# A change to a kernel

A Trainium2 kernel in raw Bass for eight cores. Each change is traced through the code before it is run; then its result is given, and at the end why.

## The inputs

From the reference program:

~~~python
D_MODEL = 1024
BATCH = 1
SEQ = 512
DEPTH = 1
N_META = 16
MLA_HEADS = 8
QK_NOPE_DIM = 128
QK_ROPE_DIM = 64
V_HEAD_DIM = 128
Q_LORA_RANK = 384
KV_LORA_RANK = 256
ROPE_THETA = 10000.0
Q_BLOCK = 128
SOFTMAX_SCALE = (QK_NOPE_DIM + QK_ROPE_DIM) ** -0.5
D_ATTN = MLA_HEADS * V_HEAD_DIM
SSM_HEADS = 16
SSM_HEAD_DIM = 64
SSM_GROUPS = 2
HEADS_PER_GROUP = SSM_HEADS // SSM_GROUPS
SSM_STATE = 128
SSM_CONV = 4
CHUNK = 128
D_SSM = SSM_HEADS * SSM_HEAD_DIM
D_XBC = D_SSM + 2 * SSM_GROUPS * SSM_STATE
D_MIX = D_ATTN + D_SSM
D_FF = 2816
FFN_CONV = 3
EPS = 1e-6
IN_SPLITS = (Q_LORA_RANK, KV_LORA_RANK, QK_ROPE_DIM, D_SSM, D_XBC, SSM_HEADS)
D_IN = sum(IN_SPLITS)
kernel_name = 'hymba_mla_ssd_convffn_layer'
_drawn_inputs = setup_inputs
def setup_inputs(seed: int = 0) -> dict:
    key = jax.random.key(seed)
    ks = jax.random.split(key, 26)
    f32 = jnp.float32
    def nrm(k, shape, scale):
        return scale * jax.random.normal(k, shape, f32)
    def gain(k, n):
        return 1.0 + 0.05 * jax.random.normal(k, (DEPTH, n), f32)
    dt0 = jnp.exp(jax.random.uniform(ks[17], (DEPTH, SSM_HEADS), f32, math.log(1e-3), math.log(1e-1)))
    return {
        'x': nrm(ks[0], (BATCH, SEQ, D_MODEL), 1.0),
        'meta_tokens': nrm(ks[1], (N_META, D_MODEL), 1.0),
        'norm_mix_pre': gain(ks[2], D_MODEL),
        'norm_mix_post': gain(ks[3], D_MODEL),
        'norm_ffn_pre': gain(ks[4], D_MODEL),
        'norm_ffn_post': gain(ks[5], D_MODEL),
        'w_in': nrm(ks[6], (DEPTH, D_MODEL, D_IN), D_MODEL ** -0.5),
        'q_a_norm': gain(ks[7], Q_LORA_RANK),
        'w_uq': nrm(ks[8], (DEPTH, Q_LORA_RANK, MLA_HEADS, QK_NOPE_DIM + QK_ROPE_DIM), Q_LORA_RANK ** -0.5),
        'kv_a_norm': gain(ks[9], KV_LORA_RANK),
        'w_ukv': nrm(ks[10], (DEPTH, KV_LORA_RANK, MLA_HEADS, QK_NOPE_DIM + V_HEAD_DIM), KV_LORA_RANK ** -0.5),
        'attn_out_norm': gain(ks[11], D_ATTN),
        'ssm_conv_w': nrm(ks[12], (DEPTH, SSM_CONV, D_XBC), SSM_CONV ** -0.5),
        'ssm_conv_b': nrm(ks[13], (DEPTH, D_XBC), 0.02),
        'ssm_dt_bias': dt0 + jnp.log(-jnp.expm1(-dt0)),
        'ssm_A_log': jnp.log(jax.random.uniform(ks[14], (DEPTH, SSM_HEADS), f32, 1.0, 16.0)),
        'ssm_D': 1.0 + 0.1 * jax.random.normal(ks[15], (DEPTH, SSM_HEADS), f32),
        'ssm_norm': gain(ks[16], D_SSM),
        'w_out': nrm(ks[18], (DEPTH, D_MIX, D_MODEL), D_MIX ** -0.5),
        'w_up': nrm(ks[19], (DEPTH, D_MODEL, 2 * D_FF), D_MODEL ** -0.5),
        'ffn_conv_w': nrm(ks[20], (DEPTH, FFN_CONV, 2 * D_FF), FFN_CONV ** -0.5),
        'ffn_conv_b': nrm(ks[21], (DEPTH, 2 * D_FF), 0.02),
        'w_down': nrm(ks[22], (DEPTH, D_FF, D_MODEL), D_FF ** -0.5),
    }
def setup_inputs(seed=0):
    import zlib
    import numpy as np
    out = dict(_drawn_inputs(seed))
    spreads = {}
    factors = {'ssm_conv_b': 3.247, 'ffn_conv_b': 3.312}
    for name, (base, spread) in spreads.items():
        noise = np.random.default_rng([zlib.crc32(name.encode()), seed]).standard_normal(out[name].shape)
        drawn = base * np.exp(spread * noise) if base else spread * noise
        out[name] = __import__('jax').numpy.asarray(drawn.astype(out[name].dtype))
    for name, factor in factors.items():
        out[name] = (out[name] * factor).astype(out[name].dtype)
    return out
~~~

## The kernel

This version passes the check below. Parts that the changes do not touch are left out, as marked.

~~~python
from contextlib import ExitStack
import concourse.bass as bass
import numpy as np
from concourse import mybir
F32 = mybir.dt.float32
F32R = mybir.dt.float32r
BF16 = mybir.dt.bfloat16
ALU = mybir.AluOpType
ACT = mybir.ActivationFunctionType
AX = mybir.AxisListType
P = 128
BANK = 512
CORES = 8
D, SEQ, META = 1024, 512, 16
TOK = META + SEQ
OWN = SEQ // CORES
HALO = 2
WIN = OWN + HALO
W0 = TOK - WIN
HALF = TOK // 2
KD = D // P
HEADS, NOPE, ROPE, DV = 8, 128, 64, 128
R_Q, R_KV = 384, 256
KQ, KKV = R_Q // P, R_KV // P
SCALE = float(NOPE + ROPE) ** -0.5
SH, SP, GROUPS, STATE, TAPS = 16, 64, 2, 128, 4
D_SSM = SH * SP
XT = D_SSM // P
HG = SH // GROUPS
GC = HG * SP
CT = XT + 2 * GROUPS
PAST = 4
KEYT = PAST + 1
D_FF, FTAPS = 2816, 3
KF = D_FF // P
CF = 2 * KF
UPC = KF // 2
ROWS = HEADS * WIN
RT = 5
RW = 106
CWIN = 70
EPS = 1e-6
NEG = -1e30
V_PRE = 0
V_QA = V_PRE + KD
V_KVA = V_QA + KQ
V_ATT = V_KVA + KKV
V_SN = V_ATT + HEADS
V_FF = V_SN + XT
V_CW = V_FF + KD
V_CB = V_CW + TAPS * CT
V_FW = V_CB + CT
V_FB = V_FW + FTAPS * CF
V_DTB = V_FB + CF
V_AL = V_DTB + 1
V_VALID = V_AL + 1
NV = V_VALID + PAST
STREAM = (
# ... lines 59 to 61 left out
    + [("B0", D, True), ("B1", D, True)]
    + [("C0", D, True), ("C1", D, True)]
    + [(f"uq{i}", min(2, 9 - 2 * i) * BANK, False) for i in range(5)]
    + [(f"uk{i}", 4 * R_KV, False) for i in range(2)]
    + [(f"z{k}", D, False) for k in range(KD)]
    + [(f"uv{i}", 4 * KKV * DV, False) for i in range(2)]
    + [(f"xs{m}", D, True) for m in range(XT)]
    + [(f"out{k}", D, False) for k in range(2 * KD)]
    + [(f"up{i}", D, False) for i in range(4 * UPC)]
    + [(f"dn{j}", D, False) for j in range(KF)]
)
AT = {name: i for i, (name, _, _) in enumerate(STREAM)}
SPLITS = [name for name, _, split in STREAM if split]
SPLIT_AT = {name: j for j, name in enumerate(SPLITS)}
SLOTS = 9
PARTS = 6
EXTRA = 14
FFN = AT["up0"]
LEAD = 4
def slot_at(i):
    if i < FFN:
        return i % SLOTS
    if i < FFN + EXTRA:
        return SLOTS + i - FFN
    turn = (i - FFN - EXTRA) % (SLOTS + EXTRA)
    return (FFN + turn) % SLOTS if turn < SLOTS else turn
def part_at(j):
    return j % PARTS
def before(place, i):
    return [b for b in range(i) if place(b) == place(i)]
def ahead(last, lead):
    last = min(last, len(SPLITS) - 1)
    return max(j for j in range(len(SPLITS)) if j <= last or AT[SPLITS[j]] <= AT[SPLITS[last]] + lead)
def layer(nc, x_t, x_win, weights, vectors, skip, gains, cos, sin, rope_win, score_mask, y_t):
    with ExitStack() as ctx:
        def sem(name):
            return ctx.enter_context(nc.semaphore(name))
        top = [(nc.sbuf_base + 63) // 64 * 64]
        def size(shape, dt):
            n = 4 if dt != BF16 else 2
            for s in shape[1:]:
                n *= s
            return n
        def fixed(name, shape, dt=F32):
            t = nc.alloc_sbuf_tensor_at(name, shape, dt, offset=top[0])
            top[0] += (size(shape, dt) + 63) // 64 * 64
            return t
        TB = 4 * TOK
# ... lines 110 to 115 left out
        after = fixed("after", [P, P])
# ... lines 117 to 154 left out
        POOL = 28
        def at(name, shape, off, dt=F32):
            assert off * TB + size(shape, dt) <= POOL * TB, name
            return nc.alloc_sbuf_tensor_at(name, shape, dt, offset=pool0 + int(off * TB))
# ... lines 159 to 193 left out
        mask32 = at("score_mask_32", [WIN, TOK], 23)
        attn_t = at("attn_t", [P, HEADS, WIN], 0)
        sq = [at(f"window_square_{i}", [P, KD, WIN], (1, 3)[i]) for i in range(2)]
        yg = at("y_gated", [P, XT, WIN], 2)
        ssm_t = at("ssm_t", [P, XT, WIN], 4)
        mix_n = at("mix_n", [P, KD, WIN], 1)
        x2g = at("x2_by_gain", [P, KD, WIN], 2)
        gain_b = at("gain_last", [P, D], 5)
        acs_mov = at("acs_moving", [WIN, SH, WIN], 0)
        dec = at("decay", [WIN, SH, WIN], 26)
        skip_d = at("skip_diagonal", [WIN, SH, WIN], 7)
        xs_tok = at("xs_tok", [WIN, D_SSM], 18)
        state = at("state", [P, D_SSM], 20)
        off = [o_x]
        def late(name, shape, dt=F32):
            t = nc.alloc_sbuf_tensor_at(name, shape, dt, offset=off[0])
            off[0] += (size(shape, dt) + 63) // 64 * 64
            assert off[0] <= o_x_end
            return t
# ... lines 213 to 232 left out
        ps = ctx.enter_context(nc.psum_tensor("ps", [P, 8, BANK], F32))
# ... lines 234 to 238 left out
        s_used = sem("block_multiplied")
# ... lines 240 to 259 left out
        s_kvhi, s_kvlo, s_kthi, s_ktlo = sem("kv_hi"), sem("kv_lo"), sem("kv_tok_hi"), sem("kv_tok_lo")
        s_plo = sem("probs_lo")
        s_S, s_max, s_exp, s_P, s_T, s_pt = (
            sem(n) for n in ("scores_ready", "max_ready", "exps_ready", "probs_ready", "probs_turned", "probs_t"))
        s_ztanh, s_zs = sem("z_tanh"), sem("z_silu")
        s_ol, s_olc = sem("o_lat_done"), sem("o_lat_copied")
        s_xg, s_gpost = sem("x_window_normed"), sem("gain_post")
        s_osq, s_ocopy, s_osum, s_oss, s_rat, s_at = (
            sem(n) for n in ("o_squared", "o_copied", "o_squares_added", "o_square_sums", "rstd_attn", "attn_t"))
        s_conv, s_tanh, s_silu = sem("conv_done"), sem("conv_tanh"), sem("silu_ready")
        s_bturn, s_btok = sem("b_turned"), sem("b_tok_ready")
        s_xturn, s_xw_tok, s_xdte, s_st = (
            sem(n) for n in ("xs_turned", "xs_tok_copied", "xs_weighted", "state_done"))
# ... lines 273 to 278 left out
        s_mixsq, s_mixss, s_ysq2, s_yb = (
            sem(n) for n in ("mix_squared", "mix_square_sums", "y_half_squared", "y_bias"))
# ... lines 281 to 285 left out
        def slot_of(name):
            return slot_at(AT[name]), len(before(slot_at, AT[name]))
        def landed(name):
            slot, n = slot_of(name)
            return s_land[slot], 16 * (n + 1)
        def used(name):
            return s_used, AT[name] + 1
        def block_of(name):
            return ring[slot_of(name)[0]][:, 0:STREAM[AT[name]][1]]
        def lower_of(name):
            return wlo[slot_of(name)[0]][:, 0:STREAM[AT[name]][1]]
        def pair(b, r=P, w=HALF):
            return ps[0:r, 2 * b:2 * b + 2, 0:w]
        def two(ap):
            return ap.rearrange("p (a b) -> p a b", a=2)
        def rows(r):
            return min(RW, ROWS - RW * r)
        def key_rows(t):
            return P if t < PAST else TOK - PAST * P
        WHOLE = ((0, HALF), (HALF, TOK))
        TILES = [("kd", 80, WHOLE), ("kv0", P, WHOLE), ("kv1", P, WHOLE), ("B0", P, WHOLE), ("B1", P, WHOLE),
                 ("C0", P, ((TOK - CWIN, TOK),)), ("C1", P, ((TOK - CWIN, TOK),))] + \
                [(f"xs{m}", P, WHOLE) for m in range(XT)]
        TILE = {name: n for n, (name, _, _) in enumerate(TILES)}
        CONVS = ["B0", "B1", "C0", "C1"] + [f"xs{m}" for m in range(XT)]
        CONV_CH = {"B0": XT, "B1": XT + 1, "C0": XT + 2, "C1": XT + 3} | {f"xs{m}": m for m in range(XT)}
        ST_SSQ, ST_RQ, ST_NM, ST_DEN, ST_RDEN, ST_LAST, ST_EPS = 0, 2, 4, 10, 16, 42, 60
        eps = stat[:, ST_EPS:ST_EPS + 1]
        def col(c, n=P):
            return stat[0:n, c:c + 1]
        block = ctx.enter_context(nc.Block())
        @block.sync
        def _(sp):
            def load(i):
                name, n, _ = STREAM[i]
                slot = slot_at(i)
                if before(slot_at, i):
                    sp.wait_ge(s_used, before(slot_at, i)[-1] + 1)
                sp.dma_start(ring[slot][:, 0:n], weights[name]).then_inc(s_land[slot], 16)
            sp.dma_start(vec[:, :], vectors).then_inc(s_vec, 16)
# ... lines 326 to 330 left out
            sp.dma_start(mask32[:, :], score_mask).then_inc(s_tab, 16)
            sp.dma_start(cos_t[:, :], cos).then_inc(s_tab, 16)
            sp.dma_start(sin_t[:, :], sin).then_inc(s_tab, 16)
            sp.dma_start(rope_q[:, :, :], rope_win).then_inc(s_tab, 16)
            sp.dma_start(skip_b[:, :], skip.broadcast_to([WIN, SH])).then_inc(s_tab, 16)
            sp.dma_start(gpost_rows[:, :], gains[0:1, :].rearrange("a (t p) -> (a t) p", p=P)).then_inc(s_tab, 16)
            for i in range(2, AT["out0"]):
                load(i)
            sp.wait_ge(*used("uv1"))
            for e in range(6):
                load(AT[f"up{e}"])
            sp.dma_start(gain_b[:, :], gains[1:2, :].broadcast_to([P, D])).then_inc(s_gain, 16)
            for i in range(AT["out0"], AT["out4"]):
                load(i)
            sp.wait_ge(s_M, 1)
            load(AT["up6"])
            for i in range(AT["out4"], AT["out8"]):
                load(i)
            sp.wait_ge(s_yps, GROUPS)
            for e in range(7, 10):
                load(AT[f"up{e}"])
            for i in range(AT["out8"], AT["up0"]):
                load(i)
            for e in range(10, EXTRA):
                load(AT[f"up{e}"])
            for i in range(AT[f"up{EXTRA}"], len(STREAM)):
                load(i)
            for half in range(2):
# ... lines 359 to 365 left out
            def step(ins):
                ins.then_inc(s_pool, 1)
                n[0] += 1
            def done():
                pool.wait_ge(s_pool, n[0])
# ... lines 371 to 399 left out
        def _(act):
            sc = nc.scalar
            n = [0]
            def step(ins):
                ins.then_inc(s_act, 1)
                n[0] += 1
            def done():
                act.wait_ge(s_act, n[0])
            made = [0]
            def upper_upto(last, lead=LEAD):
                while made[0] <= ahead(last, lead):
                    j = made[0]
                    made[0] += 1
                    w = STREAM[AT[SPLITS[j]]][1]
                    act.wait_ge(*landed(SPLITS[j]))
                    if before(part_at, j):
                        act.wait_ge(s_used, AT[SPLITS[before(part_at, j)[-1]]] + 1)
                    sc.activation(whi[part_at(j)][:, 0:w], block_of(SPLITS[j]), ACT.Copy).then_inc(s_hi, 1)
            def rstd(dst, src, scale, signal=None, r=P):
                step(sc.activation(dst, src, ACT.Ln, scale=scale, bias=eps[0:r]))
                done()
                ins = sc.activation(dst, dst, ACT.Exp, scale=-0.5)
                if signal is None:
                    step(ins)
                else:
                    ins.then_inc(signal, 1)
            def rstd_of_parts(dst, last, bias, bias_ready, squared, signal):
                act.wait_ge(*bias_ready)
                act.wait_ge(*squared)
                step(sc.activation(dst, last, ACT.Ln, scale=1.0 / D, bias=bias))
                done()
                sc.activation(dst, dst, ACT.Exp, scale=-0.5).then_inc(signal, 1)
# ... lines 432 to 489 left out
            def tanh_of(name, w=TOK):
                i = CONVS.index(name)
                act.wait_ge(s_conv, i + 1)
                if i:
                    act.wait_ge(s_silu, i)
                sc.activation(tanh_c[:, 0:w], conv[i % 2][:, 0:w], ACT.Tanh).then_inc(s_tanh, 1)
# ... lines 496 to 509 left out
            for b in range(2):
                act.wait_ge(*used(f"uq{2 * b + 2}"))
                sc.activation(q_rows[:, b * BANK:(b + 1) * BANK], ps[0:WIN, 4 + b, :], ACT.Copy).then_inc(s_qrc, 1)
            act.wait_ge(s_qturn, 1)
            sc.activation(two(qpe[:, :]), pair(3, ROPE), ACT.Copy).then_inc(s_uqc, 1)
            for b in range(2):
                act.wait_ge(s_qturn, b + 2)
                sc.activation(qnope[:, b * HALF:(b + 1) * HALF], ps[:, 4 + b, 0:HALF], ACT.Copy).then_inc(s_uqc, 1)
            tanh_of("C0", WIN)
            tanh_of("C1", WIN)
            act.wait_ge(*used("uk1"))
            sc.activation(two(qlat[:, 1, :]), pair(3), ACT.Copy).then_inc(s_qlc, 1)
            act.wait_ge(s_qlc, KKV)
            for ct in range(KKV):
# ... lines 524 to 527 left out
            def turned(r):
                act.wait_ge(s_T, r + 1)
                w = rows(r)
                step(sc.activation(probs_t[:, 0:PAST, RW * r:RW * r + w],
                                   ps[:, 4, 0:PAST * w].rearrange("p (t q) -> p t q", q=w), ACT.Copy))
                sc.activation(probs_t[0:TOK - PAST * P, PAST, RW * r:RW * r + w], ps[0:TOK - PAST * P, 5, 0:w],
                              ACT.Copy).then_inc(s_pt, 1)
            for r in range(RT + 1):
# ... lines 536 to 549 left out
                if r == 1:
                    act.wait_ge(s_kvtok, 1)
                    sc.activation(kv_tok_hi[:, 0:PAST, :], kv_tok[:, 0:PAST, :], ACT.Copy).then_inc(s_kthi, 1)
                    sc.activation(kv_tok_hi[0:TOK - PAST * P, PAST, :], kv_tok[0:TOK - PAST * P, PAST, :], ACT.Copy)\
                        .then_inc(s_kthi, 1)
            act.wait_ge(*used("z7"))
            sc.activation(zs[:, :, :].rearrange("p (a t) q -> p a (t q)", a=2), pair(3), ACT.Tanh, scale=0.5).then_inc(s_ztanh, 1)
            sc.preload_act_table_set("natural_log_exp_and_others")
            for ct in range(KKV):
                for h in range(2):
                    act.wait_ge(s_ol, 2 * ct + h + 1)
                    sc.activation(o_lat[:, ct, h * HALF:(h + 1) * HALF], ps[:, 2 * ct + h, 0:HALF], ACT.Copy)\
                        .then_inc(s_olc, 1)
            act.wait_ge(*used("uv1"))
            sc.activation(sq[0][:, :, :].rearrange("p (a h) q -> p a (h q)", a=2), pair(2), ACT.Square).then_inc(s_osq, 1)
            upper_upto(SPLIT_AT["xs3"], 0)
            act.wait_ge(s_oss, 1)
            step(sc.activation(rstd_w[:, 0, :], ps[:, 6, 0:WIN], ACT.Ln, scale=1.0 / D, bias=eps))
            done()
            sc.activation(rstd_w[:, 0, :], rstd_w[:, 0, :], ACT.Exp, scale=-0.5).then_inc(s_rat, 1)
            sc.preload_act_table(ACT.Tanh)
            def xs_copies(m):
                act.wait_ge(s_xturn, m + 1)
                sc.activation(xs_tok[:, m * P:(m + 1) * P], ps[0:WIN, 5, 0:P], ACT.Copy).then_inc(s_xw_tok, 1)
            def state_copy(d):
                act.wait_ge(s_st, d + 1)
                sc.activation(state[:, 2 * d * P:2 * (d + 1) * P], ps[:, 6, 0:2 * P], ACT.Copy).then_inc(s_stc, 1)
            def square_y(g):
                act.wait_ge(s_yg, g + 1)
                t = slice(4 * g, 4 * g + 4)
                sc.activation(sq[1][:, t, :], yg[:, t, :], ACT.Square).then_inc(s_ysq, 1)
            for m in range(XT + 2):
                if m < XT:
                    upper_upto(SPLIT_AT["xs0"] + min(XT - 1, m + 3), 0)
                    tanh_of(f"xs{m}")
                if m == 0:
                    act.wait_ge(s_bturn, 1)
                    sc.activation(b_tok[:, :, 0:STATE], ps[:, 4, :].rearrange("p (t c) -> p t c", c=P), ACT.Copy)\
                        .then_inc(s_btok, 1)
                    act.wait_ge(s_bturn, 2)
                    sc.activation(b_tok[:, :, STATE:], ps[:, 5, :].rearrange("p (t c) -> p t c", c=P), ACT.Copy)\
                        .then_inc(s_btok, 1)
                if 1 <= m <= XT:
                    xs_copies(m - 1)
                if m >= 3 and m % 2:
                    state_copy((m - 3) // 2)
                if m == XT - 1:
                    square_y(0)
            sc.preload_act_table_set("natural_log_exp_and_others")
            square_y(1)
            for g in range(GROUPS):
                act.wait_ge(s_yss, g + 1)
                step(sc.activation(rstd_w[:, g, :], ps[:, g, 0:WIN], ACT.Ln, scale=1.0 / GC, bias=eps))
                done()
                sc.activation(rstd_w[:, g, :], rstd_w[:, g, :], ACT.Exp, scale=-0.5).then_inc(s_ry, 1)
            act.wait_ge(*used(f"out{2 * KD - 1}"))
            for half in range(2):
                t = slice(4 * half, 4 * half + 4)
                sc.activation(sq[1][:, t, :].rearrange("p t q -> p (t q)"), ps[:, 2 + half, 0:4 * WIN], ACT.Square)\
                    .then_inc(s_mixsq, 1)
            act.wait_ge(s_mixss, 1)
            step(sc.activation(sums[:, :], ps[:, 4, 0:WIN], ACT.Ln, scale=1.0 / D, bias=eps))
            done()
            sc.activation(sums[:, :], sums[:, :], ACT.Exp, scale=-0.5).then_inc(s_rpost, 1)
            for half in range(2):
                t = slice(4 * half, 4 * half + 4)
                act.wait_ge(s_h1, half + 1)
                sc.activation(sq[1][:, t, :], h1[:, t, :], ACT.Square).then_inc(s_h1sq, 1)
            act.wait_ge(s_h1ss, 1)
            step(sc.activation(rstd_w[:, 0, :], ps[:, 5, 0:WIN], ACT.Ln, scale=1.0 / D, bias=eps))
# ... lines 620 to 622 left out
            def value_tap(b):
                act.wait_ge(*used(f"up{4 * b + 3}"))
                if b >= 2:
                    act.wait_ge(s_actf, b - 1)
                w, bias = V_FW + 2 * CF + KF + 2 * b, V_FB + KF + 2 * b
                sc.activation(cv[b % 2][:, 2, :], ps[:, 2 + b % 2, 2:2 + OWN], ACT.Identity, scale=vec[:, w:w + 1],
                              bias=vec[:, bias:bias + 1]).then_inc(s_vtap, 1)
# ... lines 630 to 638 left out
            done()
            act.wait_ge(*used(f"dn{KF - 1}"))
            for half in range(2):
                if half:
                    act.wait_ge(s_ygain, 1)
                sc.activation(junk[0:OWN, half * BANK:(half + 1) * BANK], ps[half * OWN:(half + 1) * OWN, half, :],
                              ACT.Square, accum_out=col(ST_LAST + half, OWN)).then_inc(s_ysq2, 1)
            rstd_of_parts(col(ST_LAST + 4, OWN), col(ST_LAST + 1, OWN), col(ST_LAST + 3, OWN), (s_yb, 1), (s_ysq2, 2),
                          s_rlast)
        @block.vector
        def _(dve):
            ve = nc.vector
            n = [0]
            def step(ins):
                ins.then_inc(s_dve, 1)
                n[0] += 1
            def done():
                dve.wait_ge(s_dve, n[0])
            made = [0]
            def lower_upto(last, lead=LEAD):
                while made[0] <= ahead(last, lead):
                    j = made[0]
                    made[0] += 1
                    w = STREAM[AT[SPLITS[j]]][1]
                    dve.wait_ge(s_hi, j + 1)
                    ve.tensor_tensor(lower_of(SPLITS[j]), block_of(SPLITS[j]),
                                     whi[part_at(j)][:, 0:w].bitcast(F32), ALU.subtract).then_inc(s_lo, 1)
            def bias_of(dst, src, squared, signal):
                dve.wait_ge(squared, 1)
                ve.tensor_scalar(dst, src, 1.0 / D, EPS, ALU.mult, ALU.add).then_inc(signal, 1)
            def heads(ap, e=SP):
                return ap.rearrange("p (h e) -> p h e", e=e)
            def over_l(ap):
                return ap.unsqueeze(2).broadcast_to([WIN, SH, WIN])
            def over_h(ap):
                return ap.unsqueeze(1).broadcast_to([WIN, SH, WIN])
# ... lines 675 to 722 left out
            def convolve(name):
                i, b = CONVS.index(name), CONVS.index(name) % 2
                c = CONV_CH[name]
                window = name[0] == "C"
                src = ps[:, 2 * (TILE[name] % 2), 0:CWIN] if window else pair(TILE[name] % 2)
                w, o = (WIN, CWIN - WIN - TAPS + 1) if window else (TOK, 0)
                dst = xpad[b][:, 0:CWIN] if window else two(xpad[b][:, TAPS - 1:TAPS - 1 + TOK])
                scale = rstd_b[:, TOK - CWIN:TOK] if window else two(rstd_b[:, :])
                if i >= 2:
                    dve.wait_ge(s_conv, i - 1)
                if window:
                    dve.wait_ge(s_cturn, int(name[1]) + 1)
                else:
                    dve.wait_ge(*used(name))
                ve.tensor_tensor(dst, src, scale, ALU.mult).then_inc(s_evac, 1)
                if name == "xs0":
                    step(ve.memset(xpad[b][:, 0:TAPS - 1], 0.0))
                    done()
                if name == "xs1":
                    step(ve.memset(xpad[b][:, 0:TAPS - 1], 0.0))
                    done()
                dve.wait_ge(s_evac, TILE[name] + 1)
                if i >= 2:
                    dve.wait_ge(s_silu, i - 1)
                if i - 2 >= CONVS.index("xs0"):
                    dve.wait_ge(s_xturn, i - 2 - CONVS.index("xs0") + 1)
                cvt = conv[b][:, 0:w]
                def tap(t):
                    return vech[:, t * CT + c:t * CT + c + 1]
                step(ve.tensor_scalar(cvt, xpad[b][:, o + TAPS - 1:o + TAPS - 1 + w], tap(TAPS - 1), tap(TAPS),
                                      ALU.mult, ALU.add))
                for t in range(TAPS - 1):
                    done()
                    ins = ve.scalar_tensor_tensor(cvt, xpad[b][:, o + t:o + t + w], tap(t), cvt, ALU.mult, ALU.add)
                    if t < TAPS - 2:
                        step(ins)
                    else:
                        ins.then_inc(s_conv, 1)
            def silu(name):
                i = CONVS.index(name)
                w = WIN if name[0] == "C" else TOK
                dst = {"B": b_t, "C": c_t}[name[0]][:, int(name[1]), :] if name[0] in "BC" else conv[i % 2][:, :]
                dve.wait_ge(s_tanh, i + 1)
                ve.scalar_tensor_tensor(dst, tanh_c[:, 0:w], 1.0, conv[i % 2][:, 0:w], ALU.add, ALU.mult)\
                    .then_inc(s_silu, 1)
# ... lines 768 to 786 left out
            def turned_by(table, half=None):
                t = rope_q[:, table, :] if half is None else rope_q[:, table, half]
                return t.unsqueeze(1).broadcast_to([WIN, HEADS, t.shape[-1]])
# ... lines 790 to 816 left out
            def probs_lower(r):
                dve.wait_ge(s_pt, r + 1)
                w, k = rows(r), TOK - PAST * P
                q = slice(RW * r, RW * r + w)
                ve.tensor_tensor(probs_lo[:, :, q], ps[:, 4, 0:PAST * w].rearrange("p (t q) -> p t q", q=w),
                                 probs_t[:, 0:PAST, q].bitcast(F32), ALU.subtract).then_inc(s_plo, 1)
                ve.tensor_tensor(probs_lo_end[:, q], ps[0:k, 5, 0:w], probs_t[0:k, PAST, q].bitcast(F32), ALU.subtract)\
                    .then_inc(s_plo, 1)
# ... lines 825 to 862 left out
            ve.scalar_tensor_tensor(zs[:, :, :].rearrange("p (a t) q -> p a (t q)", a=2),
                                    zs[:, :, :].rearrange("p (a t) q -> p a (t q)", a=2), 1.0, pair(3),
                                    ALU.add, ALU.mult).then_inc(s_zs, 1)
            dve.wait_ge(s_osq, 1)
            ve.tensor_tensor(attn_t[:, :, :].rearrange("p (a h) q -> p a h q", a=2),
                             pair(2).rearrange("p a (h q) -> p a h q", q=WIN),
                             vec[:, V_ATT:V_ATT + HEADS].rearrange("p (a h) -> p a h", a=2).unsqueeze(3)
                             .broadcast_to([P, 2, HEADS // 2, WIN]), ALU.mult).then_inc(s_ocopy, 1)
            ve.tensor_reduce(sums[:, :], sq[0][:, :, :].rearrange("p h q -> p q h"), AX.X, ALU.add).then_inc(s_osum, 1)
            lower_upto(SPLIT_AT["xs3"], 0)
            def over_tiles(ap, n):
                return ap.unsqueeze(1).broadcast_to([P, n, WIN])
            def gate_y(g):
                t = slice(4 * g, 4 * g + 4)
                dve.wait_ge(s_yps, g + 1)
                dve.wait_ge(s_zs, 1)
                ve.scalar_tensor_tensor(yg[:, t, :].rearrange("p t q -> p (t q)"), zs[:, t, :].rearrange("p t q -> p (t q)"),
                                        0.5, ps[:, 7 - g, 0:4 * WIN], ALU.mult, ALU.mult).then_inc(s_yg, 1)
            def weigh(m):
                dve.wait_ge(s_xturn, m + 1)
                if m >= 4:
                    dve.wait_ge(s_st, m // 2 - 1)
                w = w_st[:, :, 2 * m:2 * m + 2].unsqueeze(3).broadcast_to([P, PAST, 2, SP])
                ve.tensor_tensor(xdte[m // 2 % 2][:, :, m % 2 * P:(m % 2 + 1) * P].rearrange("p t (h e) -> p t h e", e=SP),
                                 ps[:, 4, :].rearrange("p (t h e) -> p t h e", h=2, e=SP), w, ALU.mult)\
                    .then_inc(s_xdte, 1)
            dve.wait_ge(s_wst, 1)
            for m in range(XT + 1):
                if m < XT:
                    lower_upto(SPLIT_AT["xs0"] + min(XT - 1, m + 3), 0)
                    convolve(f"xs{m}")
                    if m == 1:
                        dve.wait_ge(s_rat, 1)
                        dve.wait_ge(s_ocopy, 1)
                        ve.tensor_tensor(attn_t[:, :, :], attn_t[:, :, :], over_tiles(rstd_w[:, 0, :], HEADS), ALU.mult)\
                            .then_inc(s_at, 1)
                    silu(f"xs{m}")
                if m:
                    weigh(m - 1)
                if m == 3:
                    dve.wait_ge(s_cb, 1)
                    dve.wait_ge(s_dec2, 1)
                    ve.tensor_tensor(dec[:, :, :].rearrange("p (g h) l -> p g h l", g=GROUPS),
                                     dec[:, :, :].rearrange("p (g h) l -> p g h l", g=GROUPS),
                                     ps[0:WIN, 7, 0:GROUPS * WIN].rearrange("p (g l) -> p g l", l=WIN).unsqueeze(2)
                                     .broadcast_to([WIN, GROUPS, HG, WIN]), ALU.mult).then_inc(s_decm, 1)
                if m == 2:
                    ve.tensor_tensor(skip_d[:, :, :], over_h(ident[0:WIN, 0:WIN]), over_l(skip_b[:, :]), ALU.mult)\
                        .then_inc(s_skipd, 1)
                if m == 4:
                    dve.wait_ge(s_skipd, 1)
                    dve.wait_ge(s_decm, 1)
                    ve.tensor_tensor(dec[:, :, :], dec[:, :, :], skip_d[:, :, :], ALU.add).then_inc(s_M, 1)
                if m == XT - 1:
                    gate_y(0)
            gate_y(1)
            for g in range(GROUPS):
                t = slice(4 * g, 4 * g + 4)
                dve.wait_ge(s_ysq, g + 1)
                ve.tensor_tensor(yg[:, t, :], yg[:, t, :],
                                 vec[:, V_SN + 4 * g:V_SN + 4 * g + 4].unsqueeze(2).broadcast_to([P, 4, WIN]), ALU.mult)\
                    .then_inc(s_ygain0, 1)
            for g in range(GROUPS):
                t = slice(4 * g, 4 * g + 4)
                dve.wait_ge(s_ry, g + 1)
                dve.wait_ge(s_ygain0, g + 1)
                ve.tensor_tensor(ssm_t[:, t, :], yg[:, t, :], over_tiles(rstd_w[:, g, :], 4), ALU.mult).then_inc(s_ssm, 1)
            dve.wait_ge(s_gpost, 1)
            for half in range(2):
                t = slice(4 * half, 4 * half + 4)
                dve.wait_ge(s_mixsq, half + 1)
                step(ve.tensor_tensor(mix_n[:, t, :], ps[:, 2 + half, 0:4 * WIN].rearrange("p (t q) -> p t q", q=WIN),
                                      gpost[:, t].unsqueeze(2).broadcast_to([P, 4, WIN]), ALU.mult))
            dve.wait_ge(s_rpost, 1)
            done()
            for half in range(2):
                t = slice(4 * half, 4 * half + 4)
                step(ve.tensor_tensor(mix_n[:, t, :], mix_n[:, t, :], over_tiles(sums[:, :], 4), ALU.mult))
                done()
                ve.tensor_tensor(h1[:, t, :], mix_n[:, t, :], xw[:, t, :], ALU.add).then_inc(s_h1, 1)
            dve.wait_ge(s_h1, 2)
            step(ve.tensor_tensor(x2g[:, :, :], h1[:, :, :], vec[:, V_FF:V_FF + KD].unsqueeze(2).broadcast_to([P, KD, WIN]),
# ... lines 945 to 950 left out
            def ffn_chunk(b):
                dve.wait_ge(*used(f"up{4 * b + 3}"))
                if b >= 2:
                    dve.wait_ge(s_actf, b - 1)
# ... lines 955 to 976 left out
            def gate(b):
                dst, out = cv[b % 2], act[:, 2 * b:2 * b + 2, :]
                dve.wait_ge(s_fth, b + 1)
                dve.wait_ge(s_fconv, b + 1)
                step(ve.scalar_tensor_tensor(out, th[b % 2][:, :, :], 1.0, dst[:, 0:2, :], ALU.add, ALU.mult))
                done()
                ve.tensor_tensor(out, out, dst[:, 2:4, :], ALU.mult).then_inc(s_actf, 1)
            for b in range(UPC):
                ffn_chunk(b)
                gate(b)
            dve.wait_ge(*used(f"dn{KF - 1}"))
            dve.wait_ge(s_gain, 16)
            for half in (1, 0):
# ... lines 990 to 1001 left out
        def _(pe):
            mm = nc.tensor.matmul
            def split_ready(name):
                j = SPLIT_AT[name]
                pe.wait_ge(s_lo, j + 1)
                return whi[part_at(j)], lower_of(name)
            def turn(out_ap, in_ap, k):
                return nc.tensor.transpose(out_ap, in_ap, ident[0:k, 0:k])
# ... lines 1010 to 1023 left out
            def rows_by(outs, x_hi, x_lo, hi, lo, cols, first, last):
                for out, w in zip(outs, cols):
                    mm(out, x_hi, hi[:, w], start=first, stop=False)
                    mm(out, x_lo, hi[:, w], start=False, stop=False)
                    ins = mm(out, x_hi, lo[:, w], start=False, stop=last)
                return ins
            HALVES = (slice(0, BANK), slice(BANK, 2 * BANK))
# ... lines 1031 to 1143 left out
            def scores(r):
                q = slice(RW * r, RW * r + rows(r))
                for h, (c0, c1) in enumerate(WHOLE):
                    out = ps[0:rows(r), 2 * ((r + 1) % 2) + h, 0:HALF]
                    for ct in range(KKV):
                        mm(out, qlat_hi[:, ct, q], kv_hi[:, ct, c0:c1], start=ct == 0, stop=False)
                        mm(out, qlat_hi[:, ct, q], kv_lo[:, ct, c0:c1], start=False, stop=False)
                        mm(out, qlat_lo[:, ct, q], kv_hi[:, ct, c0:c1], start=False, stop=False)
                    mm(out, qpe[:, q], kpe_t[:, c0:c1], start=False, stop=False)
                    ins = mm(out, pick_bf[:, q], mask_bf[:, c0:c1], start=False, stop=True)
                ins.then_inc(s_S, 1)
            def turn_probs(r):
                w = rows(r)
                for t in range(KEYT):
                    k = key_rows(t)
                    out = ps[:, 4, t * w:(t + 1) * w] if t < PAST else ps[0:k, 5, 0:w]
                    ins = turn(out, probs[r % 2][0:w, t * P:t * P + k], w)
                ins.then_inc(s_T, 1)
            H = P // 2
            def by_channels(bank, w, moving, first, last):
                for t in range(KD):
                    for half in range(2):
                        w0 = t * P + half * H
                        ins = mm(ps[half * H:(half + 1) * H, bank + t // 4, t % 4 * WIN:(t % 4 + 1) * WIN], w[:, w0:w0 + H],
                                 moving, start=first and t % 4 == 0, stop=last and t % 4 == 3)
                return ins
            def z_cols(k):
                pe.wait_ge(*landed(f"z{k}"))
                by_channels(6, block_of(f"z{k}"), xg[:, k, :], k == 0, k == KD - 1).then_inc(s_used, 1)
# ... lines 1173 to 1215 left out
            for i in range(2):
# ... lines 1217 to 1219 left out
                for hh in range(4):
                    h = 4 * i + hh
                    for ct in range(KKV):
                        o = (hh * KKV + ct) * DV
                        for half in range(2):
                            ins = mm(ps[half * H:(half + 1) * H, 4 + i, hh * WIN:(hh + 1) * WIN], w[:, o + half * H:o + half * H + H],
                                     o_lat[:, ct, h * WIN:(h + 1) * WIN], start=ct == 0 and hh == 0,
                                     stop=ct == KKV - 1 and hh == 3)
                ins.then_inc(s_used, 1)
            def turn_values(m):
                pe.wait_ge(s_silu, CONVS.index(f"xs{m}") + 1)
                if m:
                    pe.wait_ge(s_xdte, m)
                    pe.wait_ge(s_xw_tok, m)
                else:
                    pe.wait_ge(s_btok, GROUPS)
                x = conv[CONVS.index(f"xs{m}") % 2]
                for t in range(PAST):
                    turn(ps[:, 4, t * P:(t + 1) * P], x[:, t * P:(t + 1) * P], P)
                turn(ps[0:WIN, 5, 0:P], x[:, win], P).then_inc(s_xturn, 1)
            def past_state(d):
                pe.wait_ge(s_xdte, 2 * d + 2)
                pe.wait_ge(*((s_stc, d) if d else (s_at, 1)))
                g = d // (XT // 2 // GROUPS)
                for t in range(PAST):
                    ins = mm(ps[:, 6, 0:2 * P], b_tok[:, t, g * STATE:(g + 1) * STATE], xdte[d % 2][:, t, :],
                             start=t == 0, stop=t == PAST - 1)
                ins.then_inc(s_st, 1)
            def out_cols(k, moving):
                pe.wait_ge(*landed(f"out{k}"))
                by_channels(2, block_of(f"out{k}"), moving, k == 0, k == 2 * KD - 1).then_inc(s_used, 1)
            def y_cols(g):
                pe.wait_ge(s_stc, (g + 1) * (XT // 2 // GROUPS))
                pe.wait_ge(s_M, 1)
                pe.wait_ge(s_ctw, 1)
                pe.wait_ge(s_xw_tok, (g + 1) * (XT // GROUPS))
                for t in range(4):
                    for part in range(2):
                        for half in range(2):
                            h = g * HG + 2 * t + half
                            out = ps[half * H:(half + 1) * H, 7 - g, t * WIN:(t + 1) * WIN]
                            if part == 0:
                                mm(out, state[:, h * SP:(h + 1) * SP], ctw[:, h, :], start=t == 0, stop=False)
                            else:
                                ins = mm(out, xs_tok[:, h * SP:(h + 1) * SP], dec[:, h, :], start=False, stop=t == 3)
                ins.then_inc(s_yps, 1)
            def y_sums(g):
                pe.wait_ge(s_ysq, g + 1)
                for t in range(4):
                    ins = mm(ps[:, g, 0:WIN], ones[:, :], sq[1][:, 4 * g + t, :], start=t == 0, stop=t == 3)
                ins.then_inc(s_yss, 1)
            for m in range(XT):
                if m < 2:
                    pe.wait_ge(s_olc, 2 * KKV)
                else:
                    pe.wait_ge(s_evac, TILE[f"xs{m}"] - 1)
                tile(f"xs{m}")
                if m == 0:
                    pe.wait_ge(s_osum, 1)
                    pe.wait_ge(s_zs, 1)
                    mm(ps[:, 6, 0:WIN], ones[:, :], sums[:, :], start=True, stop=True).then_inc(s_oss, 1)
                    pe.wait_ge(s_ocopy, 1)
                    for g in range(GROUPS):
                        for t in range(PAST):
                            ins = turn(ps[:, 4 + g, t * P:(t + 1) * P], b_t[:, g, t * P:(t + 1) * P], P)
                        ins.then_inc(s_bturn, 1)
                if m == 2:
                    pe.wait_ge(s_zs, 1)
                    for g in range(GROUPS):
                        ins = mm(ps[0:WIN, 7, g * WIN:(g + 1) * WIN], b_t[:, g, win], c_t[:, g, :], start=True, stop=True)
                    ins.then_inc(s_cb, 1)
                if m:
                    turn_values(m - 1)
                if m >= 3 and m % 2:
                    past_state((m - 3) // 2)
                if m == XT - 1:
                    y_cols(0)
            pe.wait_ge(s_at, 1)
            pe.wait_ge(s_evac, TILE["xs6"] + 1)
            for k in range(3):
                out_cols(k, attn_t[:, k, :])
            turn_values(XT - 1)
            for k in range(3, 5):
                out_cols(k, attn_t[:, k, :])
            past_state(XT // 2 - 1)
            out_cols(5, attn_t[:, 5, :])
            y_cols(1)
            pe.wait_ge(s_evac, TILE["xs7"] + 1)
            y_sums(0)
            out_cols(6, attn_t[:, 6, :])
            y_sums(1)
            out_cols(7, attn_t[:, 7, :])
            for k in range(KD):
                if k % 4 == 0:
                    pe.wait_ge(s_ssm, k // 4 + 1)
                out_cols(KD + k, ssm_t[:, k, :])
            def window_sums(bank, squared, signal):
                for t in range(KD):
                    if t % 4 == 0:
                        pe.wait_ge(squared, t // 4 + 1)
                    ins = mm(ps[:, bank, 0:WIN], ones[:, :], sq[1][:, t, :], start=t == 0, stop=t == KD - 1)
                ins.then_inc(signal, 1)
            window_sums(4, s_mixsq, s_mixss)
            window_sums(5, s_h1sq, s_h1ss)
            for c in range(UPC):
# ... lines 1325 to 1330 left out
                for i in range(4):
# ... lines 1332 to 1335 left out
                    for kk in range(2):
                        k = 2 * i + kk
                        for t in range(4):
                            for half in range(2):
                                w0 = kk * BANK + t * P + half * H
                                ins = mm(ps[half * H:(half + 1) * H, (6, 2)[t // 2] + c % 2, t % 2 * WIN:(t % 2 + 1) * WIN],
                                         w[:, w0:w0 + H], x2t[:, k, :], start=k == 0 and t % 2 == 0,
                                         stop=k == KD - 1 and t % 2 == 1)
                    ins.then_inc(s_used, 1)
            def down(j):
                pe.wait_ge(s_actf, j // 2 + 1)
                pe.wait_ge(*landed(f"dn{j}"))
                w = block_of(f"dn{j}")
                for half in range(2):
                    ins = mm(ps[half * OWN:(half + 1) * OWN, half, :], act[:, j, :], w[:, HALVES[half]], start=j == 0,
                             stop=j == KF - 1)
                ins.then_inc(s_used, 1)
            for j in range(KF):
                down(j)
def rope_tables(dim, theta=10000.0):
    f = np.float32
    inv = (f(theta) ** (-np.arange(0, dim, 2, dtype=f) / f(dim))).astype(f)
    ang = inv[:, None] * np.arange(TOK, dtype=f)[None, :]
    c, s = np.cos(ang).astype(f), np.sin(ang).astype(f)
    return np.concatenate([c, c]), np.concatenate([-s, s])
def columns(v):
    return np.ascontiguousarray(v).reshape(-1, P).T
def k_tiles(w):
    return w.reshape(w.shape[0] // P, P, w.shape[1]).transpose(1, 0, 2)
# ... lines 1365 to 1399 left out
def kernel(x, meta_tokens, norm_mix_pre, norm_mix_post, norm_ffn_pre, norm_ffn_post, w_in, q_a_norm, w_uq, kv_a_norm,
# ... lines 1401 to 1439 left out
    dram = {name: nc.dram_tensor(name, a.shape, F32, kind="ExternalInput").ap() for name, a in maps[0].items()}
    y = nc.dram_tensor("y_own_d", (OWN, D), F32, kind="ExternalOutput").ap()
# ... lines 1442 to 1446 left out
~~~

## The check

Each version is built for the chip and then run in the instruction-level simulator with its race detector on. The run must end, and the outputs must be finite and agree with the reference within bounds. A version can fail by a data race, a semaphore race, a deadlock, NaN or inf, wrong values, a read of memory that it has not written, or a refusal by the build. The simulator fills memory that was never written with NaN and refuses most reads of bytes that still belong to an earlier tile.

## Change 1, to the kernel above

~~~diff
--- before.py
+++ after.py
@@ -65,8 +65,12 @@
     + [(f"uk{i}", 4 * R_KV, False) for i in range(2)]
     + [(f"z{k}", D, False) for k in range(KD)]
     + [(f"uv{i}", 4 * KKV * DV, False) for i in range(2)]
-    + [(f"xs{m}", D, True) for m in range(XT)]
-    + [(f"out{k}", D, False) for k in range(2 * KD)]
+    + [(f"xs{m}", D, True) for m in range(3)]
+    + [(f"out{k}", D, False) for k in range(4)]
+    + [("xs3", D, True)]
+    + [(f"out{k}", D, False) for k in range(4, KD)]
+    + [(f"xs{m}", D, True) for m in range(4, XT)]
+    + [(f"out{k}", D, False) for k in range(KD, 2 * KD)]
     + [(f"up{i}", D, False) for i in range(4 * UPC)]
     + [(f"dn{j}", D, False) for j in range(KF)]
 )
@@ -197,6 +201,7 @@
         yg = at("y_gated", [P, XT, WIN], 2)
         ssm_t = at("ssm_t", [P, XT, WIN], 4)
         mix_n = at("mix_n", [P, KD, WIN], 1)
+        mix_a = at("mix_of_attention", [P, KD, WIN], 11)
         x2g = at("x2_by_gain", [P, KD, WIN], 2)
         gain_b = at("gain_last", [P, D], 5)
         acs_mov = at("acs_moving", [WIN, SH, WIN], 0)
@@ -263,6 +268,7 @@
             sem(n) for n in ("scores_ready", "max_ready", "exps_ready", "probs_ready", "probs_turned", "probs_t"))
         s_ztanh, s_zs = sem("z_tanh"), sem("z_silu")
         s_ol, s_olc = sem("o_lat_done"), sem("o_lat_copied")
+        s_mixac, s_mixt = sem("mix_attention_copied"), sem("mix_added")
         s_xg, s_gpost = sem("x_window_normed"), sem("gain_post")
         s_osq, s_ocopy, s_osum, s_oss, s_rat, s_at = (
             sem(n) for n in ("o_squared", "o_copied", "o_squares_added", "o_square_sums", "rstd_attn", "attn_t"))
@@ -334,22 +340,22 @@
             sp.dma_start(rope_q[:, :, :], rope_win).then_inc(s_tab, 16)
             sp.dma_start(skip_b[:, :], skip.broadcast_to([WIN, SH])).then_inc(s_tab, 16)
             sp.dma_start(gpost_rows[:, :], gains[0:1, :].rearrange("a (t p) -> (a t) p", p=P)).then_inc(s_tab, 16)
-            for i in range(2, AT["out0"]):
+            for i in range(2, AT["out4"]):
                 load(i)
             sp.wait_ge(*used("uv1"))
             for e in range(6):
                 load(AT[f"up{e}"])
             sp.dma_start(gain_b[:, :], gains[1:2, :].broadcast_to([P, D])).then_inc(s_gain, 16)
-            for i in range(AT["out0"], AT["out4"]):
+            for i in range(AT["out4"], AT["out10"]):
                 load(i)
             sp.wait_ge(s_M, 1)
             load(AT["up6"])
-            for i in range(AT["out4"], AT["out8"]):
+            for i in range(AT["out10"], AT["out14"]):
                 load(i)
             sp.wait_ge(s_yps, GROUPS)
             for e in range(7, 10):
                 load(AT[f"up{e}"])
-            for i in range(AT["out8"], AT["up0"]):
+            for i in range(AT["out14"], AT["up0"]):
                 load(i)
             for e in range(10, EXTRA):
                 load(AT[f"up{e}"])
@@ -562,7 +568,7 @@
                         .then_inc(s_olc, 1)
             act.wait_ge(*used("uv1"))
             sc.activation(sq[0][:, :, :].rearrange("p (a h) q -> p a (h q)", a=2), pair(2), ACT.Square).then_inc(s_osq, 1)
-            upper_upto(SPLIT_AT["xs3"], 0)
+            upper_upto(SPLIT_AT["xs2"], 0)
             act.wait_ge(s_oss, 1)
             step(sc.activation(rstd_w[:, 0, :], ps[:, 6, 0:WIN], ACT.Ln, scale=1.0 / D, bias=eps))
             done()
@@ -580,7 +586,6 @@
                 sc.activation(sq[1][:, t, :], yg[:, t, :], ACT.Square).then_inc(s_ysq, 1)
             for m in range(XT + 2):
                 if m < XT:
-                    upper_upto(SPLIT_AT["xs0"] + min(XT - 1, m + 3), 0)
                     tanh_of(f"xs{m}")
                 if m == 0:
                     act.wait_ge(s_bturn, 1)
@@ -591,10 +596,15 @@
                         .then_inc(s_btok, 1)
                 if 1 <= m <= XT:
                     xs_copies(m - 1)
+                if m == 3:
+                    act.wait_ge(*used("out7"))
+                    sc.activation(mix_a[:, :, :].rearrange("p (a t) q -> p a (t q)", a=2), pair(3), ACT.Copy).then_inc(s_mixac, 1)
                 if m >= 3 and m % 2:
                     state_copy((m - 3) // 2)
                 if m == XT - 1:
                     square_y(0)
+                if m < XT - 2:
+                    upper_upto(SPLIT_AT["xs0"] + m + 2, 0)
             sc.preload_act_table_set("natural_log_exp_and_others")
             square_y(1)
             for g in range(GROUPS):
@@ -602,11 +612,10 @@
                 step(sc.activation(rstd_w[:, g, :], ps[:, g, 0:WIN], ACT.Ln, scale=1.0 / GC, bias=eps))
                 done()
                 sc.activation(rstd_w[:, g, :], rstd_w[:, g, :], ACT.Exp, scale=-0.5).then_inc(s_ry, 1)
-            act.wait_ge(*used(f"out{2 * KD - 1}"))
             for half in range(2):
                 t = slice(4 * half, 4 * half + 4)
-                sc.activation(sq[1][:, t, :].rearrange("p t q -> p (t q)"), ps[:, 2 + half, 0:4 * WIN], ACT.Square)\
-                    .then_inc(s_mixsq, 1)
+                act.wait_ge(s_mixt, half + 1)
+                sc.activation(sq[1][:, t, :], mix_n[:, t, :], ACT.Square).then_inc(s_mixsq, 1)
             act.wait_ge(s_mixss, 1)
             step(sc.activation(sums[:, :], ps[:, 4, 0:WIN], ACT.Ln, scale=1.0 / D, bias=eps))
             done()
@@ -869,7 +878,7 @@
                              vec[:, V_ATT:V_ATT + HEADS].rearrange("p (a h) -> p a h", a=2).unsqueeze(3)
                              .broadcast_to([P, 2, HEADS // 2, WIN]), ALU.mult).then_inc(s_ocopy, 1)
             ve.tensor_reduce(sums[:, :], sq[0][:, :, :].rearrange("p h q -> p q h"), AX.X, ALU.add).then_inc(s_osum, 1)
-            lower_upto(SPLIT_AT["xs3"], 0)
+            lower_upto(SPLIT_AT["xs2"], 0)
             def over_tiles(ap, n):
                 return ap.unsqueeze(1).broadcast_to([P, n, WIN])
             def gate_y(g):
@@ -889,7 +898,6 @@
             dve.wait_ge(s_wst, 1)
             for m in range(XT + 1):
                 if m < XT:
-                    lower_upto(SPLIT_AT["xs0"] + min(XT - 1, m + 3), 0)
                     convolve(f"xs{m}")
                     if m == 1:
                         dve.wait_ge(s_rat, 1)
@@ -899,7 +907,7 @@
                     silu(f"xs{m}")
                 if m:
                     weigh(m - 1)
-                if m == 3:
+                if m == 5:
                     dve.wait_ge(s_cb, 1)
                     dve.wait_ge(s_dec2, 1)
                     ve.tensor_tensor(dec[:, :, :].rearrange("p (g h) l -> p g h l", g=GROUPS),
@@ -909,12 +917,14 @@
                 if m == 2:
                     ve.tensor_tensor(skip_d[:, :, :], over_h(ident[0:WIN, 0:WIN]), over_l(skip_b[:, :]), ALU.mult)\
                         .then_inc(s_skipd, 1)
-                if m == 4:
+                if m == 6:
                     dve.wait_ge(s_skipd, 1)
                     dve.wait_ge(s_decm, 1)
                     ve.tensor_tensor(dec[:, :, :], dec[:, :, :], skip_d[:, :, :], ALU.add).then_inc(s_M, 1)
                 if m == XT - 1:
                     gate_y(0)
+                if m < XT - 2:
+                    lower_upto(SPLIT_AT["xs0"] + m + 2, 0)
             gate_y(1)
             for g in range(GROUPS):
                 t = slice(4 * g, 4 * g + 4)
@@ -930,8 +940,14 @@
             dve.wait_ge(s_gpost, 1)
             for half in range(2):
                 t = slice(4 * half, 4 * half + 4)
+                dve.wait_ge(*used(f"out{2 * KD - 1}"))
+                dve.wait_ge(s_mixac, 1)
+                ve.tensor_tensor(mix_n[:, t, :], ps[:, 2 + half, 0:4 * WIN].rearrange("p (t q) -> p t q", q=WIN),
+                                 mix_a[:, t, :], ALU.add).then_inc(s_mixt, 1)
+            for half in range(2):
+                t = slice(4 * half, 4 * half + 4)
                 dve.wait_ge(s_mixsq, half + 1)
-                step(ve.tensor_tensor(mix_n[:, t, :], ps[:, 2 + half, 0:4 * WIN].rearrange("p (t q) -> p t q", q=WIN),
+                step(ve.tensor_tensor(mix_n[:, t, :], mix_n[:, t, :],
                                       gpost[:, t].unsqueeze(2).broadcast_to([P, 4, WIN]), ALU.mult))
             dve.wait_ge(s_rpost, 1)
             done()
@@ -1247,7 +1263,8 @@
                 ins.then_inc(s_st, 1)
             def out_cols(k, moving):
                 pe.wait_ge(*landed(f"out{k}"))
-                by_channels(2, block_of(f"out{k}"), moving, k == 0, k == 2 * KD - 1).then_inc(s_used, 1)
+                ins = by_channels(2 if k >= KD else 6, block_of(f"out{k}"), moving, k % KD == 0, k % KD == KD - 1)
+                ins.then_inc(s_used, 1)
             def y_cols(g):
                 pe.wait_ge(s_stc, (g + 1) * (XT // 2 // GROUPS))
                 pe.wait_ge(s_M, 1)
@@ -1283,32 +1300,29 @@
                         for t in range(PAST):
                             ins = turn(ps[:, 4 + g, t * P:(t + 1) * P], b_t[:, g, t * P:(t + 1) * P], P)
                         ins.then_inc(s_bturn, 1)
-                if m == 2:
-                    pe.wait_ge(s_zs, 1)
+                if m == 4:
                     for g in range(GROUPS):
                         ins = mm(ps[0:WIN, 7, g * WIN:(g + 1) * WIN], b_t[:, g, win], c_t[:, g, :], start=True, stop=True)
                     ins.then_inc(s_cb, 1)
                 if m:
                     turn_values(m - 1)
+                if m in (2, 3):
+                    pe.wait_ge(s_at, 1)
+                    for k in range(4 * m - 8, 4 * m - 4):
+                        out_cols(k, attn_t[:, k, :])
                 if m >= 3 and m % 2:
+                    if m == 3:
+                        pe.wait_ge(s_mixac, 1)
                     past_state((m - 3) // 2)
                 if m == XT - 1:
                     y_cols(0)
-            pe.wait_ge(s_at, 1)
             pe.wait_ge(s_evac, TILE["xs6"] + 1)
-            for k in range(3):
-                out_cols(k, attn_t[:, k, :])
             turn_values(XT - 1)
-            for k in range(3, 5):
-                out_cols(k, attn_t[:, k, :])
             past_state(XT // 2 - 1)
-            out_cols(5, attn_t[:, 5, :])
             y_cols(1)
             pe.wait_ge(s_evac, TILE["xs7"] + 1)
             y_sums(0)
-            out_cols(6, attn_t[:, 6, :])
             y_sums(1)
-            out_cols(7, attn_t[:, 7, :])
             for k in range(KD):
                 if k % 4 == 0:
                     pe.wait_ge(s_ssm, k // 4 + 1)
~~~

### Trace

1. The hunks in order.
- `STREAM`: new order xs0-2, out0-3, xs3, out4-7, xs4-7, out8-15. `AT`, slots and `s_used` thresholds follow it.
- `mix_a`: pool unit 11. New semaphores `s_mixac`, `s_mixt`.
- Sync: load ranges are cut at out4, out10 and out14.
- ACT: upper halves are made later. At m=3 `mix_a` is copied from banks 6 and 7. The mix squares read `mix_n`, not PSUM.
- DVE: lower halves move later, `s_decm` goes from m=3 to m=5 and `s_M` from m=4 to m=6. A new add writes `mix_n`, and the gain multiply runs in place.
- PE: out0-7 use banks 6/7, out8-15 banks 2/3. The B/C product moves to m=4, and out0-7 are issued at m=2 and m=3.

2. Does PE consume in stream order, as `used(name)` = AT+1 demands? Let X = AT["xs0"]. The stream is xs0-2 at X..X+2, out0-3 at X+3..6, xs3 at X+7, out4-7 at X+8..11, xs4-7 at X+12..15, out8-15 at X+16..23, up0 at X+24. PE runs `tile` of xs0, xs1, xs2, then `for k in range(4 * m - 8, 4 * m - 4)` gives 0..3 at m=2. Then come xs3, k=4..7 at m=3, xs4-xs7, and `out_cols(KD + k...)`. The orders agree. FFN is unchanged at X+24.

3. Split buffers. Lower halves use `wlo[slot_of(name)[0]]`. The old xs slots were X..X+7 mod 9. The new ones are X, X+1, X+2, X+7 and X+12..15, which is X+3..6 mod 9: the same set. `part_at` depends on the order in `SPLITS`, which is unchanged; xs6 reuses the part of xs0 and xs7 that of xs1, behind the `s_used` wait. The body of `tile` is partly left out.

4. Can Sync block PE? The first range ends at X+7, whose slot needs used X-2 (uv0). Then up0-5 load after uv1. The next range is X+8..X+17; X+12 (xs4) needs used X+3 (out0), and X+17 needs used X+8 (out4). Both are used by m=3. Only then comes `sp.wait_ge(s_M, 1)`. All xs blocks are loaded by that point, so reaching `s_M` needs no later load. X+18..21 need used X+9..12. `s_yps` = 2 needs no out block past 7. X+22 and X+23 need used X+13 and X+14. No cycle through Sync.

5. ACT, DVE and PE from m=0 to m=3. Uppers and lowers of xs0-2 precede the loop. At m=0, `upper_upto(SPLIT_AT["xs0"] + m + 2, 0)` adds none; m=1 adds xs3, m=2 xs4, m=3 xs5.
 PE m=2 runs xs2, `turn_values(1)`, then waits `s_at`. That comes from DVE m=1, fed by `s_rat` before ACT's loop. out0 completes, so xs4 can land. ACT's upper of xs4 ends its m=2 and DVE's lower of xs4 ends its m=2.
 PE m=3 needs only lower xs3 (DVE m=1), silu xs2, `s_xdte` 2 and `s_xw_tok` 2, all ahead of those waits. It then issues out4-7.
 ACT m=3: tanh xs3, `xs_copies(2)` (`s_xturn` 3, set by PE before out4), `used("out7")`, the copy, then `state_copy(0)` on `s_st` 1. PE waits `s_mixac` before `past_state(0)`, and ACT sends it before waiting for `s_st`. No cycle.

6. A middle and last trip. PE m=4 needs lower xs4 and issues `s_cb`. m=5 needs lower xs5, made at the end of DVE m=3 once ACT's m=3 ends. DVE m=5 waits `s_cb` (PE m=4) and increments `s_decm`. ACT m=5 ends with upper xs7 after `state_copy(1)`, fed by PE m=5. DVE m=6 increments `s_M`.
 PE m=7 tiles xs7, turns xs6, runs `past_state(2)`, then `y_cols(0)` waits `s_M` and `s_stc` 2, both earlier. DVE m=7 `gate_y(0)` waits `s_yps` 1. After the loop `y_cols(1)` waits `s_stc` 4 and `s_xw_tok` 8, from ACT m=9 and m=8. It terminates.

7. Banks 6 and 7. Before out0, readers are zs on `pair(3)` (PE waited `s_zs` at m=0) and the Ln on bank 6. The Ln precedes `s_rat`, which precedes `s_at`, waited before out0. The group stays open from m=2 to m=3; between come tile xs3 (banks 0-3) and `turn_values(2)` (banks 4, 5). The Trainium skill's PSUM page says a `first_mm` clears a whole bank over its quadrants. Here `start=first and t % 4 == 0` fires once per bank and 64-partition half, and later column groups find clear bits. Nothing else starts a group in those banks meanwhile.

8. Does the ACT copy of both banks meet a PE write? The next writers are `past_state(0)` on bank 6 and the `s_cb` product on bank 7 at m=4. Both come after `pe.wait_ge(s_mixac, 1)`. The removed `s_zs` wait at m=2 is covered by the m=0 wait. `y_cols(0)` on bank 7 waits `s_M`, after DVE read the product; `y_cols(1)` on bank 6 waits `s_stc` 4. Ordered.

9. Banks 2 and 3 for out8-15. xs6 has TILE 13, hence `pair(1)`; `pe.wait_ge(s_evac, TILE["xs6"] + 1)` remains. out8 has k % KD == 0, so it starts, and out15 stops. `y_sums` in banks 0 and 1 still follows the wait for xs7's evacuation. The add reads after `used(out15)`. FFN writes to these banks depend on `h1`, hence on that add.

10. Mix tail. DVE adds into `mix_n`, `s_mixt` 1 and 2; ACT squares after each; DVE's in-place multiply waits `s_mixsq` half+1, which also covers its own add landing. ACT lost its `used(out15)` wait before overwriting `sq[1]`. The readers were `y_sums`; ACT waited `s_yss` up to 2, and `s_mixt` carries out15 too. `mix_n` at unit 1 covers `sq[0]`, read before `s_osum`, which PE waited for long before out15. `step` counts are unchanged in balance.

11. Legality and shapes. The add has one PSUM input and one SBUF input, both full-partition, output fp32 SBUF. The copy's `pair(3)` is [128, 2, 264] against 4 × 66 = 264. It is legal. `attn_t` is complete at `s_at`. Numerically the attention and SSM sums are added once, and the squares are taken before the gain, as before.

12. Early loads over live memory? up6 still follows `s_M`, the last read of `skip_d`. up7-9 still follow `s_yps` 2. up10-13 formerly followed used X+14 = out6; now X+14 is xs6, weaker. But `s_yps` 2 also precedes them, implying silu xs7, all turns, all state matmuls and copies. The old out6 added only evacuation of xs7, also implied by silu, and `y_sums(0)` reading `sq[1]`, at unit 3, which stays in use later. No buffer is seen to lose its guard.

13. `mix_a` space. It is 8 × 66 × 4 = 2112 bytes, exactly one unit, 11 to 12, within 28. Named neighbours are `skip_d` 7-9, `gain_b` 5-7, `xs_tok` 18-20. The placement of the up0-5 slots is left out. They need 24576 bytes; units 9-11, 12-18 and 22-26 would hold six of 4096 with unit 11 left over, which is consistent but not proof.

14. Weighing. No cycle, bank conflict or lost sum appears in the printed lines. The riskiest new access is the `mix_a` copy from banks 6 and 7, closed by `pe.wait_ge(s_mixac, 1)` before `past_state(0)`. The remaining doubt is unit 11's tenants in omitted lines. The forecast is a pass.

Verdict before the run: it passes the check (chance of passing: 85 in 100).

### Result

The version passed the check. It also gave the right result on a Trainium2 chip.

## Why change 1 passed

A near version deadlocked:

~~~text
DeadlockException: Deadlock detected!
simulate(): machine quiescent with 6 timeline(s) still parked — deadlock:
  Core 0: DVE waits for ACT, ACT waits for SP, SP waits for PE, PE waits for DVE.
  Core 0: DVE is stuck at I-1123 (TensorTensor, kernel.py:670): upper_ready (Sem138) is 15 and must be >= 16. ACT I-696 (Activation, kernel.py:421) would add 1, but comes 1 instruction after I-695, where ACT is stuck; 3 more instructions would add to it.
  Core 0: ACT is stuck at I-695 (EventSemaphore, just before kernel.py:421): block_landed_4 (Sem118) is 64 and must be >= 80. SP I-311 (DMACopy, kernel.py:328) would add 16, but SP is stuck at it; 3 more instructions would add to it.
[cut]
~~~

From that version to this one (the hunks that bear on the fault; 5 others are left out):

~~~diff
--- before.py
+++ after.py
@@ -66,6 +66,8 @@
     + [(f"z{k}", D, False) for k in range(KD)]
     + [(f"uv{i}", 4 * KKV * DV, False) for i in range(2)]
-    + [(f"xs{m}", D, True) for m in range(4)]
-    + [(f"out{k}", D, False) for k in range(KD)]
+    + [(f"xs{m}", D, True) for m in range(3)]
+    + [(f"out{k}", D, False) for k in range(4)]
+    + [("xs3", D, True)]
+    + [(f"out{k}", D, False) for k in range(4, KD)]
     + [(f"xs{m}", D, True) for m in range(4, XT)]
     + [(f"out{k}", D, False) for k in range(KD, 2 * KD)]
@@ -585,5 +587,4 @@
             for m in range(XT + 2):
                 if m < XT:
-                    upper_upto(SPLIT_AT["xs0"] + min(XT - 1, m + 3), 0)
                     tanh_of(f"xs{m}")
                 if m == 0:
@@ -603,4 +604,6 @@
                 if m == XT - 1:
                     square_y(0)
+                if m < XT - 2:
+                    upper_upto(SPLIT_AT["xs0"] + m + 2, 0)
             sc.preload_act_table_set("natural_log_exp_and_others")
             square_y(1)
@@ -896,5 +899,4 @@
             for m in range(XT + 1):
                 if m < XT:
-                    lower_upto(SPLIT_AT["xs0"] + min(XT - 1, m + 3), 0)
                     convolve(f"xs{m}")
                     if m == 1:
@@ -922,4 +924,6 @@
                 if m == XT - 1:
                     gate_y(0)
+                if m < XT - 2:
+                    lower_upto(SPLIT_AT["xs0"] + m + 2, 0)
             gate_y(1)
             for g in range(GROUPS):
@@ -1304,9 +1307,11 @@
                 if m:
                     turn_values(m - 1)
-                if m == 2:
+                if m in (2, 3):
                     pe.wait_ge(s_at, 1)
-                    for k in range(KD):
+                    for k in range(4 * m - 8, 4 * m - 4):
                         out_cols(k, attn_t[:, k, :])
                 if m >= 3 and m % 2:
+                    if m == 3:
+                        pe.wait_ge(s_mixac, 1)
                     past_state((m - 3) // 2)
                 if m == XT - 1:
~~~

The fragile place is when ACT and DVE ask for `xs4`. With X = `AT["xs0"]`, `xs4` is block X+12 and reuses the slot of X+3, so `load` waits for `s_used` X+4. PE's increments from `xs0` on are `xs0`, `xs1`, `xs2`, `out0`, so `out0` must be multiplied first. That needs `s_at`, from DVE's trip m=1.

The near version called `upper_upto` and `lower_upto` with `min(XT - 1, m + 3)` at the top of the trip, so m=1 asked for `xs4` before `convolve("xs1")` and the `s_at` multiply. The message fits. DVE lacks upper 16, and three more increments would follow (`xs5` to `xs7`), so 16 is `xs4`. ACT waits for `block_landed_4` 80, and SP sits at the load that would add it. PE's line is cut; likely it is in `turn_values(1)`, waiting for the silu of `xs1`.

Here `upper_upto(SPLIT_AT["xs0"] + m + 2, 0)` and its `lower_upto` twin close the trip, so `xs4` is asked for at the end of m=2, after `s_at` and `weigh(1)`. The rule comes from the code: in-order waits must form no cycle.

`STREAM` now also matches PE's order. The near stream put `xs3` before `out0`, while PE multiplied `out0` first, so the count X+4 would have freed `xs3`'s slot too early (not run).

The trace in hindsight. The forecast was right. Step 5 decided it: "m=2 xs4" at the end of the trip, after the `s_at` that `out0` needs; steps 2 and 4 supply the matching order and "X+12 (xs4) needs used X+3 (out0)".

Step 5 is false in "PE m=3 needs only lower xs3 (DVE m=1), silu xs2, `s_xdte` 2 and `s_xw_tok` 2": it also waits for `s_evac` 9, which the silu of `xs1` already implies. Step 7 is false in "tile xs3 (banks 0-3)": `TILE["xs3"]` is 10, so `convolve` reads `pair(0)`, banks 0 and 1. Neither changes the verdict.

Step 3 left the body of `tile` open. Step 13 guessed the places of `up0` to `up5`; the pass shows no fault from unit 11, not those places.

To carry over. When multiplies are moved ahead of blocks in a slot ring, check for each prefetch wait which multiply frees its slot, and that the waiting engine has already issued everything that multiply needs. Check too that the stream order equals PE's order, since one counter frees every slot.
